# Transformer layer with compressed, selected and windowed attention branches

A Trainium2 kernel in Tile, and a series of changes to it. Each change is traced through the code, then its result is given.

After a modulated layer norm and projections, `Att.run` walks 32 units: 16 of side "a" (branches "s" and "w" besides the compressed branch in `C`), then 16 of side "b". For each unit `C` prepares the transposed queries and, on side "a" from `qt` 4 on, the block selection `sel`; `M` finds the maxima and builds `qb`, whose rows from 64 on carry the selection and the negated maxima; `score` forms keys times queries in banks 0 and 1 and takes the exponential; `weigh` and `combine` finish the unit. `C`, `M` and the projection work in `Fill` are generators that `run` advances between score steps, so work of later units is interleaved with the current unit. Tile orders accesses to the same bytes in the order in which the code writes them and adds the semaphores. Tiles that live only on one side stand in a pool `sidea` that the first side "b" call of `C` closes and replaces by `sideb`.

## The inputs

The reference program's inputs, by name, type and shape:

~~~text
x: float32 [1, 1024, 1024]
c: float32 [1, 1024]
positions: int32 [1, 1024]
w_ada: float32 [1, 1024, 3072]
b_ada: float32 [1, 3072]
w_in: float32 [1, 1024, 5144]
cmp_pos_k: float32 [1, 32, 64]
cmp_w1_k: float32 [1, 2048, 256]
cmp_w2_k: float32 [1, 256, 64]
cmp_pos_v: float32 [1, 32, 64]
cmp_w1_v: float32 [1, 2048, 256]
cmp_w2_v: float32 [1, 256, 64]
sinks: float32 [1, 8]
w_up_a: float32 [1, 512, 1024]
w_up_b: float32 [1, 512, 1024]
w_out: float32 [1, 1024, 1024]
ln_g: float32 [1, 1024]
ln_b: float32 [1, 1024]
~~~

## The kernel

This version passes the check below. Parts that the changes do not touch are left out, as marked.

~~~python
import math
from contextlib import ExitStack
import concourse.bass as bass
import concourse.tile as tile
from concourse import mybir
F32 = mybir.dt.float32
F32R = mybir.dt.float32r
BF = mybir.dt.bfloat16
F16 = mybir.dt.float16
I32 = mybir.dt.int32
AF = mybir.ActivationFunctionType
OP = mybir.AluOpType
AX = mybir.AxisListType
PSUM = bass.MemoryType.PSUM
DRAM = bass.MemoryType.DRAM
D = 1024
S = 1024
NT = 8
KT = 8
IN_W = 5144
OFF_QA, OFF_KV, OFF_ZA, OFF_QB, OFF_KVB, OFF_ZB, OFF_GM = 0, 512, 1304, 1816, 2328, 2584, 3096
NEG = -1e30
LN_EPS = 1e-5
ALPHA = 2.0 ** 0.25
POFF = math.log(16.0)
SCALE = 0.125
EORD = (1,0,1)
XB = 8
HP = 200
QB = 12
WARM = 0
AHEAD = 4
PARTS = 4
TRB = (2, 3, 4, 5)
MS, PJ = (2, 3, 4), (6, 7)
ANCH, ANCHB = 9, 2
# ... lines 37 to 39 left out
PEJ = 1
U0 = 6
CAT = 1
TPOOL, TCUT = 0, (256, 256)
MROW = 1
KEEP = 4
GPAD = 56
CW = 20
M0 = 0
TAB = 2
UACT = (2, 3, 4, 5, 6, 7)
M1N = 0
ADA1 = 7
ACT_STATS, DVE_NORM, DVE_EVAC = (), (2, 4, 5), ()
RATIO = {'start': 9.0, 'e': 0.9, 'a': 1.25, 'b': 1.0}
EU = 1
GMC = 0
QL = 1
ST = (0, 1)
GRP = 1
PB, EB = 3, 2
UP, DOWN = (0, 1, 2, 3, 4, 5, 6, 7), (7, 6, 5, 4, 3, 2, 1, 0)
ORD = {"a": (UP, UP), "b": (UP, UP)}
PACK = 1
MX = 4
FLIP = 1000
RP = 1
KOA = 1
KHL = 2
RB = 3
CMIX = 1.0
CM = 1
TINY = 1.1754943508222875e-38
TWO_PI = 6.283185307179586
# ... lines 74 to 76 left out
VW = 129
N1, N2 = 496, 296
INV_FREQ = [10000.0 ** (-j / 32.0) for j in range(32)]
def rawap(t, off, dims):
    return bass.AP(tensor=t.tensor, offset=t.offset + off, ap=[list(t.ap[0])] + [list(d) for d in dims])
class Banks:
    def __init__(self, L, ids):
        self.L, self.ids, self.n = L, ids, 0
    def tile(self, shape=(128, 512), dt=F32, **kw):
        self.n += 1
        return self.L.bank(self.ids[(self.n - 1) % len(self.ids)], shape, dt)
class Layer:
    def __init__(self, ctx, tc, ins, out, dbg=None):
        self.tc, self.nc, self.I, self.out, self.dbg = tc, tc.nc, ins, out, dbg or {}
        self.ctx = ctx
        self.flip = 0
        self.low = [None, None, None]
    def mm(self, out, l, r, start, stop):
        return self.nc.tensor.matmul(out, l, r, start=start, stop=stop, skip_group_check=True)
    def bank(self, i, shape=(128, 512), dt=F32):
        return self.pb.tile(list(shape), dt, name=f"bank{i}", tag=f"bank{i}", bufs=1)
    def dump(self, name, ap):
        if name in self.dbg:
            self.nc.sync.dma_start(self.dbg[name], ap)
    def pool(self, name, bufs=1, space=None, side=None):
        kw = dict(name=name, bufs=bufs, reuse_waits="tile")
        if space is not None:
            kw["space"] = space
        if side is not None:
            kw["side"] = side
        cm = self.tc.tile_pool(**kw)
        p = cm.__enter__()
        return p, cm
    def close(self, cm):
        cm.__exit__(None, None, None)
    def identities(self):
        nc = self.nc
        ones = self.ones = self.su.tile([128, 128], F32, name="ones")
        nc.gpsimd.memset(ones, 1.0)
        self.mhalf, self.onec, self.poff = (self.c.tile([128, 1], F32, name=n) for n in ("mhalf", "onec", "poff"))
        self.ccol = self.c.tile([128, 8], F32, name="ccol")
        self.idf = self.c.tile([128, 128], F32, name="idf")
        nc.gpsimd.affine_select(self.idf, ones, pattern=[[1, 128]], compare_op=OP.is_equal, fill=0.0, base=0,
                                channel_multiplier=-1)
        nc.gpsimd.memset(self.mhalf, -0.5)
        nc.gpsimd.memset(self.onec, 1.0)
        nc.gpsimd.memset(self.poff, POFF)
    def consts(self):
# ... lines 125 to 127 left out
        self.idr = self.c.tile([128, 128], F32R, name="idr")
        nc.gpsimd.tensor_copy(self.idr, self.idf)
        self.mk = c.tile([128, 640], F32, name="mk")
# ... lines 131 to 135 left out
        self.mkt = c.tile([128, 2, 128], F32, name="mkt")
# ... lines 137 to 140 left out
        self.vis = c.tile([128, NT, 64], F32, name="vis")
# ... lines 142 to 145 left out
        self.forced = c.tile([128, NT, 16], F32, name="forced")
# ... lines 147 to 154 left out
        self.ew = c.tile([128, 128], F32, name="ew")
        nc.gpsimd.affine_select(self.ew, ones, pattern=[[0, 128]], compare_op=OP.is_equal, fill=0.0, base=-81,
                                channel_multiplier=1)
    def block_rows(self, b):
        nc = self.nc
        nc.gpsimd.memset(b, 1.0)
        nc.gpsimd.affine_select(b, b, pattern=[[1, 1024]], compare_op=OP.is_ge, fill=0.0, base=64 * 64,
                                channel_multiplier=-64)
        nc.gpsimd.affine_select(b, b, pattern=[[-1, 1024]], compare_op=OP.is_ge, fill=0.0, base=63 - 64 * 64,
                                channel_multiplier=64)
        nc.gpsimd.affine_select(b, b, pattern=[[0, 1024]], compare_op=OP.is_ge, fill=1.0, base=79,
                                channel_multiplier=-1)
        nc.gpsimd.affine_select(b, b, pattern=[[0, 1024]], compare_op=OP.is_ge, fill=0.0, base=80,
                                channel_multiplier=-1)
    def tables(self):
        nc, c, su = self.nc, self.c2, self.su
        pos = self.pos
        fr = su.tile([128, 32], F32, name="freq")
        for j in range(32):
            nc.gpsimd.memset(fr[:, j:j + 1], INV_FREQ[j])
        scr = su.tile([128, 4, 8, 32], F32, name="scr", tag="scr")
# ... lines 176 to 191 left out
        self.cos = c.tile([128, 8, 32], F32, name="cos")
        self.sin = c.tile([128, 8, 32], F32, name="sin")
        self.nsin = c.tile([128, 8, 32], F32, name="nsin")
        hp = su.tile([128, 1], F32, name="half_pi")
# ... lines 196 to 201 left out
    def w_in_src(self, col, n):
        w = self.I["w_in"].rearrange("l d c -> (l d) c")
        return lambda k: w[k * 128:(k + 1) * 128, col:col + n]
    def load_w(self, src, k, n, rawp, wp, eng, **place):
        nc = self.nc
        room = -(-n // 64) * 64
        raw = rawp.tile([128, max(n, 512) if rawp is self.rawp else n], F32, name="raw", tag="raw")[:, :n]
        self.rows_in = nc.sync.dma_start(raw, src(k)).ins
        hl = wp.tile([128, 2, room], F32R, name="whl", **(place or {"tag": "w"}))
        h, l = hl[:, 0, :n], hl[:, 1, :n]
        self.cast = nc.scalar.copy(h, raw).ins
        low = eng.tensor_tensor(l, raw, h.bitcast(F32), op=OP.subtract).ins
        self.low = [self.cast, low, self.low[1]]
        return h, l
    def load_w2(self, src, n, rawp, wp, eng):
        nc = self.nc
        raw = rawp.tile([128, 2, n], F32, name="raw", tag="raw")
        nc.sync.dma_start(raw, src)
        hl = wp.tile([128, 2, 2, n], F32R, name="whl", tag="w")
        nc.scalar.copy(hl[:, 0], raw)
        eng.tensor_tensor(hl[:, 1], raw, hl.bitcast(F32)[:, 0], op=OP.subtract)
        return [(hl[:, 0, i, :], hl[:, 1, i, :]) for i in range(2)]
    def proj(self, ps, t, w, ks=range(KT), first=0, last=KT - 1):
        tok = slice(t * 128, t * 128 + 128)
        for k in ks:
            h, l = w[k]
            self.mm(ps, self.uH[:, k, tok], h, k == first, False)
            self.mm(ps, self.uH[:, k, tok], l, False, False)
            self.mm(ps, self.uL[:, k, tok], h, False, k == last)
    def rope(self, dst, src, t, tp, eng, cos=None, sin=None):
# ... lines 232 to 235 left out
        a = tp.tile([128, 2 * n, 32], F32, name="rope_a", tag="rope_a", bufs=bufs)
        b = tp.tile([128, n, 2, 32], F32, name="rope_b", tag="rope_b", bufs=bufs)
# ... lines 238 to 245 left out
    def split_k(self, kr, tp):
        nc = self.nc
        hl = tp.tile([128, 2, 2, 64], F32R, name="khl", tag="khl", bufs=KHL if tp is self.pe else 2)
        nc.scalar.copy(hl[:, :, 0, :], kr)
        nc.gpsimd.tensor_tensor(hl[:, :, 1, :], kr, hl.bitcast(F32)[:, :, 0, :], op=OP.subtract)
        return hl
# ... lines 252 to 263 left out
    def v_max(self, br, t):
        self.nc.vector.tensor_reduce(self.vm[br][:, t:t + 1], self.vr[br][:, t], axis=AX.X, op=OP.max,
                                     apply_absolute_value=True)
    def v_split(self, br, ps, tp):
        nc = self.nc
        m = tp.tile([128, 4], F32, name="vmx" + br)
# ... lines 270 to 284 left out
    def start(self):
# ... lines 286 to 291 left out
        ada0 = su.tile([128, KT, 2, 128], F32, name="wada", tag="wada", bufs=4)
        def load_ada(j):
            wt[j] = su.tile([128, KT, 2, 128], F32, name="wada", tag="wada", bufs=4) if j else ada0
            for i in range(2):
                nc.sync.dma_start(wt[j][:, :, i, :], wa[:, :, i * D + j * 128:i * D + j * 128 + 128])
        src = self.w_in_src(OFF_KV, N1)
        for t in range(NT):
# ... lines 299 to 304 left out
            xt.append(su.tile([128, D], F32, name="x", tag="x", bufs=XB))
            nc.sync.dma_start(xt[t], x[t])
            if t == CAT:
                crow = su.tile([8, 128], F32, name="crow")
                nc.sync.dma_start(crow, I["c"].rearrange("a (k p) -> (a k) p", p=128))
                brow = su.tile([16, 128], F32, name="brow")
                nc.sync.dma_start(brow, I["b_ada"].rearrange("a (k p) -> (a k) p", p=128)[0:16])
                pi = su.tile([8, 128], I32, name="pos_i")
# ... lines 313 to 315 left out
        lnT = su.tile([128, KT, S], F32, name="lnT")
        self.identities()
        ps, wps = self.bank(7), self.bank(6)
        def warm(n):
            for i in range(n):
                nc.tensor.transpose(ps[:, 128:256], self.idf, self.idf)
        warm(CW)
        csg = su.tile([8, 128], F32, name="csg")
# ... lines 324 to 327 left out
        pf = su.tile([8, 128], F32, name="pos_f")
        nc.vector.tensor_copy(pf, pi)
        nc.tensor.transpose(ps[:, 24:32], pf, self.idf[:8, :8])
        bcol = su.tile([128, 16], F32, name="bcol")
        self.pos = su.tile([128, 8], F32, name="pos")
# ... lines 333 to 339 left out
        def modulate(j):
# ... lines 341 to 345 left out
            elif j < PEJ:
# ... lines 347 to 350 left out
                r = su.tile([1, 256], F32, name="modrow", tag="modrow", bufs=2)
# ... lines 352 to 354 left out
            else:
                run = ps[:, 0:256].rearrange("p (i c) -> p i c", i=2)
                ac = su.tile([128, 2, 128], F32, name="modacc", tag="modacc", bufs=2)
# ... lines 358 to 363 left out
            mc = su.tile([128, 2], F32, name="mc", tag="mc", bufs=2)
# ... lines 365 to 371 left out
        def make_u(j, mc, parts=1, which=None):
            n = S // parts
            for i in range(parts) if which is None else which:
                tok = slice(i * n, i * n + n)
                l = lnT[:, j, tok]
                if j in UACT:
                    nc.scalar.activation(l, l, AF.Identity, bias=mc[:, 0:1], scale=mc[:, 1:2])
                else:
                    nc.vector.tensor_scalar(l, l, mc[:, 1:2], mc[:, 0:1], op0=OP.mult, op1=OP.add)
                nc.scalar.copy(self.uH[:, j, tok], l)
                nc.gpsimd.tensor_tensor(self.uL[:, j, tok], l, self.uH.bitcast(F32)[:, j, tok], op=OP.subtract)
        trs = [Banks(self, range(6)), Banks(self, TRB)]
        ln = []
        for t in range(NT):
# ... lines 386 to 394 left out
            for hf in range(2):
                p = trs[t >= 4].tile([128, 4, 128])
# ... lines 397 to 426 left out
        def first(j, t):
            tok = slice(t * 128, t * 128 + 128)
            a = acc[t][:, :N1]
            h, l = w[j]
            self.mm(a, self.uH[:, j, tok], h, j == 0 and t != 6, False)
            self.mm(a, self.uH[:, j, tok], l, False, False)
            self.mm(a, self.uL[:, j, tok], h, False, j == KT - 1)
# ... lines 434 to 441 left out
    def ln_start(self, x, act, p):
        nc = self.nc
        v = p.tile([128, 8], F32, name="lnv", tag="lnv", bufs=8)
        nm, ss, rstd, nb = (v[:, i:i + 1] for i in range(4))
        if act:
            jk = p.tile([128, D], BF, name="lnjk", tag="scr")
# ... lines 448 to 451 left out
        else:
            st = p.tile([128, 2, 6], F32, name="lnst", tag="lnst", bufs=3)
# ... lines 454 to 461 left out
    def rstd(self, out, var):
        self.nc.gpsimd.tensor_scalar(out, var, LN_EPS, None, op0=OP.add)
        self.nc.gpsimd.tensor_tensor(out, out, self.mhalf, op=OP.pow)
    def evac_c1(self, t, pss, tp, trp):
        nc = self.nc
        raws = []
        for i, ps in enumerate(pss):
            kr = tp.tile([128, 128], F32, name="kr", tag="kr", bufs=4)
            vraw = tp.tile([128, 128], F32, name="vraw", tag="vraw", bufs=4)
# ... lines 471 to 475 left out
        trc = trp.tile([128, 2, 2, 128], F32)
# ... lines 477 to 485 left out
    def sel_keys(self, t, tp, trp):
        self.kv_tail(t, self.ksr[:, t], "s", tp, trp, self.nc.gpsimd)
    def evac_c2(self, t, ps, tp, trp):
        nc = self.nc
        n = 512 - N1
        nc.scalar.copy(self.vr["s"][:, t, 128 - n:128], ps[:, 0:n])
        nc.scalar.copy(self.vr["w"][:, t], ps[:, n + 128:n + 256])
        nc.scalar.activation(self.gts[:, t, :], ps[:, n + 256:n + 280], AF.Sigmoid)
        self.v_max("s", t)
        self.v_max("w", t)
        self.kv_tail(t, ps[:, n:n + 128], "w", tp, trp, nc.vector)
    def kv_tail(self, t, rows, br, tp, trp, eng):
        kr = tp.tile([128, 128], F32, name="kr2", tag="kr", bufs=4 if tp is self.pe else 2)
        self.rope(kr, rows, t, tp, eng)
        hl = self.split_k(kr.rearrange("p (h d) -> p h d", h=2), tp)
        if t % 2 == 0:
            self.hl0[br] = hl
        else:
            self.k_out([self.hl0[br], hl], self.K[br], t - 1, trp.tile([128, 2, 2, 128], F32R))
    def new_kv(self, ps, br, vp):
        self.K[br] = [p.tile([128, 2, 1024], F32R, name=f"K{br}{g}") for g, p in enumerate(ps)]
        if len(self.K) == 2:
            for x in self.K:
                self.V[x] = [p.tile([128, 1088], F16, name=f"V{x}{g}") for g, p in enumerate(ps)]
                self.V[x] = [v[:, :NT * VW].rearrange("p (t c) -> p t c", c=VW) for v in self.V[x]]
        self.new_v(br, vp)
    def new_v(self, br, vp):
        self.vinv[br] = self.c2.tile([128, 1], F32, name="vinv" + br)
        self.vr[br] = vp.tile([128, NT, 128], F32, name="vr" + br, tag="vr" + br)
        self.vm[br] = vp.tile([128, NT], F32, name="vm" + br)
    def fixed_kv(self, br, es=None):
        nc = self.nc
        for g in range(2):
            nc.gpsimd.memset(self.V[br][g][:, :, 64:65], 1.0)
            dst = self.K[br][g][64:128, 1, :]
            if br == "w":
                nc.gpsimd.tensor_copy(dst.rearrange("p (a b) -> p a b", a=8),
                                      self.ew[64:128, None, :].to_broadcast([64, 8, 128]))
            else:
                nc.gpsimd.tensor_copy(dst, es[64:128, :])
    def compress(self, cp, hp):
        nc, I = self.nc, self.I
        rows_in = self.rows_in
        def load(dst, src):
            with self.tc.issue_after(rows_in):
                nc.sync.dma_start(dst, src)
        for v, nm in enumerate("kv"):
            prow = cp.tile([16, 128], F32, name="prow", tag="prow")
# ... lines 534 to 538 left out
            w2 = cp.tile([128, 2, 128], F32, name="w2", tag="w2")
# ... lines 540 to 545 left out
            for i2 in range(8):
                wt = self.w1p.tile([128, 2, 256], F32, name="w1t", tag="w1t")
# ... lines 548 to 552 left out
            rows = cp.tile([128, 512], F32, name="hrow", tag="hrow")
# ... lines 554 to 559 left out
            hs = cp.tile([128, 2, 127], F32, name="hs", tag="hs")
            hb = cp.tile([128, 2], F32, name="hbias", tag="hbias", bufs=2)
            nc.vector.tensor_tensor(hs, turned[:, 0:2, 1:128], h2[:, :, 0:127], op=OP.add)
            nc.vector.tensor_tensor(hb, turned[:, 0:2, 0], h2[:, :, 127], op=OP.add)
            if v == 0:
                h = cp.tile([128, 2, 126], F32, name="hidk", tag="hid")
            else:
                h = cp.tile([128, 2, 2, 128], F32, name="hidv", tag="hid")
                nc.gpsimd.memset(h, 0.0)
            for f in range(2):
                sg = cp.tile([128, 128], F32, name="hsg", tag="hsg", bufs=2)
# ... lines 571 to 581 left out
            if v == 0:
# ... lines 583 to 585 left out
                kc = cp.tile([128, 2, 64], F32, name="kc")
                nc.gpsimd.memset(kc, 0.0)
                nc.vector.tensor_copy(kc[:, :, 0:63], o[:, :126].rearrange("p (g c) -> p g c", g=2))
                nc.scalar.copy(self.kcd[:, :, 0, :], kc)
                nc.vector.tensor_tensor(self.kcd[:, :, 1, :], kc, self.kcd.bitcast(F32)[:, :, 0, :], op=OP.subtract)
            else:
# ... lines 592 to 600 left out
def mix(a, b, share=1.0):
    ta = tb = 0.0
    for x in a:
        ta += x or 0
        while b is not None and tb < ta * share:
            try:
                tb += next(b) or 0.02
            except StopIteration:
                b = None
    if b is not None:
        for _ in b:
            pass
class Att:
    def __init__(self, L, q, work):
        self.L, self.q, self.w = L, q, work
        self.ms, self.st, self.av = Banks(L, MS), Banks(L, ST), Banks(L, (5,))
        nc = L.nc
        self.nc = nc
        self.U = {}
        self.qbt = []
        for i in range(2):
            q = work.tile([128, 4, 128], F32R, name=f"qbt{i}")
            nc.gpsimd.tensor_copy(q.rearrange("p h d -> p (h d)"), L.mk[:, 128:129].to_broadcast([128, 512]))
            self.qbt.append(q)
        self.p0 = work.tile([128, 128], F32, name="p0")[:, :68]
        self.wx, self.wx_cm = L.pool("sidea", 1, side="right")
        nc.gpsimd.memset(self.p0, 0.0)
        self.n, self.last = 0, []
        self.off = [True, True]
    def rows_off(self, i):
        if not self.off[i]:
            self.nc.gpsimd.tensor_copy(self.qbt[i][:, :, 64:80],
                                       self.L.mk[:, 128:129, None].to_broadcast([128, 4, 16]))
            self.off[i] = True
    def C(self, u):
        L, nc, w = self.L, self.nc, self.w
        side, g, qt = u
        st = self.U[u] = {}
        q = self.q[u].rearrange("p (h d) -> p h d", h=4)
        qat = w.tile([128, 4, 2, 64], F32R, name="qat", tag="qat")
        self.n += 1
        if side == "a":
            qbt = self.qbt[self.n % 2]
        else:
            if len(self.qbt) == 2:
                L.close(self.wx_cm)
                self.wx, self.wx_cm = L.pool("sideb", 1, side="right")
                self.qbt.append(self.wx.tile([128, 4, 128], F32R, name="qbt2"))
                nc.gpsimd.tensor_copy(self.qbt[2].rearrange("p h d -> p (h d)"), L.mk[:, 128:129].to_broadcast([128, 512]))
                self.nb = 0
            i = (1, 2, 0)[self.nb % 3]
            if i < 2:
                self.rows_off(i)
            qbt = self.qbt[i]
            st["n"] = self.nb
            self.nb += 1
        st["qbt"] = qbt
        nc.scalar.copy(qat[:, :, 0, :], q)
        (nc.gpsimd if QL else nc.vector).tensor_tensor(qat[:, :, 1, :], q, qat.bitcast(F32)[:, :, 0, :],
                                                       op=OP.subtract)
        (nc.gpsimd.tensor_copy if QL == 2 else nc.scalar.copy)(qbt[:, :, 0:64], q)
        yield 0
        tr = self.ms.tile([128, 4, 128], F32R)
        for h in range(4):
            self.last.append(nc.tensor.transpose(tr[:, h, :], qat[:, h].rearrange("p a d -> p (a d)"), L.idr).ins)
        if side == "b" and st["n"] % 4 == 1:
            qa = self.wx.tile([128, 512], F32R, name="qa3", tag="qa3")
        else:
            qa = w.tile([128, 512], F32R, name="qa", tag="qa", bufs=3)
        st["qa"] = qa
        nc.scalar.copy(qa, tr.bitcast(F32).rearrange("p h t -> p (h t)"))
        yield 0.25
        if side == "b":
            return
        sc = self.ms.tile([128, 4, 2, 64])
        for h in range(4):
            self.last.append(L.mm(sc[:, h].rearrange("p i c -> p (i c)"), qa[:, h * 128:h * 128 + 128],
                             L.kcd[:, g].rearrange("p i c -> p (i c)"), True, True).ins)
        t = self.wx.tile([128, 4, 64], F32, name="cs", tag="cs")
        nc.vector.tensor_tensor(t, sc[:, :, 1, :], L.vis[:, qt, None, :].to_broadcast([128, 4, 64]), op=OP.add)
        nc.vector.tensor_tensor(t, t, sc[:, :, 0, :], op=OP.add)
        sm = self.wx.tile([128, 4, 8], F32, name="csm", tag="csm", bufs=2)[:, :, :4]
        nc.vector.tensor_reduce(sm[:, 0], t, axis=AX.X, op=OP.max)
        (nc.gpsimd if CM else nc.vector).tensor_tensor(t, t, sm[:, 0, :, None].to_broadcast([128, 4, 64]), op=OP.subtract)
        e = t
        nc.scalar.activation(e, t, AF.Exp, scale=SCALE)
        yield 0.45
        nc.vector.tensor_reduce(sm[:, 1], e, axis=AX.X, op=OP.add)
        nc.vector.reciprocal(sm[:, 2], sm[:, 1])
        nc.gpsimd.tensor_tensor(e, e, sm[:, 2, :, None].to_broadcast([128, 4, 64]), op=OP.mult)
        pc = self.wx.tile([128, 4, 64], F32, name="cp", tag="cp")
        nc.vector.scalar_tensor_tensor(pc.rearrange("p h c -> p (h c)"), e.rearrange("p h c -> p (h c)"), TINY,
# ... lines 693 to 697 left out
        if qt >= 4:
            nc.vector.tensor_reduce(self.p0[:, 1:64], pc[:, :, 0:63].rearrange("p h c -> p c h"), axis=AX.X, op=OP.add)
            im = self.wx.tile([128, 4, 16], F32, name="imp", tag="imp")
            nc.vector.tensor_reduce(im[:, 0], self.p0[:, 0:64].rearrange("p (j i) -> p j i", i=4), axis=AX.X, op=OP.add)
            nc.gpsimd.tensor_tensor(im[:, 0], im[:, 0], rawap(self.p0, 4, [[4, 16]]), op=OP.add)
            nc.gpsimd.tensor_tensor(im[:, 1], im[:, 0], L.forced[:, qt], op=OP.add)
            m8 = self.wx.tile([128, 80], F32, name="m8", tag="m8")[:, :8]
            nc.vector.max(m8, im[:, 1])
            nc.vector.match_replace(im[:, 2], m8, im[:, 1], -3e38)
            sel = st["sel"] = self.wx.tile([128, 16], F32, name="sel", tag="sel", bufs=3)
            nc.vector.tensor_scalar(sel, im[:, 2], -2e38, NEG, op0=OP.is_gt, op1=OP.mult)
            nc.gpsimd.tensor_copy(qbt[:, :, 64:80], sel[:, None, :].to_broadcast([128, 4, 16]))
            self.off[self.n % 2] = False
        else:
            self.rows_off(self.n % 2)
        yield 0
        tp = self.ms.tile([128, 2, 128])
        for j in range(2):
            self.last.append(nc.tensor.transpose(tp[:, j, :], pc[:, 2 * j:2 * j + 2, :].rearrange("p h c -> p (h c)"), L.idf).ins)
        pT = self.wx.tile([128, 2, 128], F32, name="pT", tag="pT")
        nc.scalar.copy(pT, tp)
        yield 0.25
        oc = self.ms.tile([128, 4, 64])
        for j in range(2):
            self.last.append(L.mm(oc[:, 2 * j:2 * j + 2, :].rearrange("p h d -> p (h d)"), pT[:, j, :], L.vcb[:, g, :],
                             True, True).ins)
        nc.vector.tensor_tensor(q, oc, self.gate(u, 0)[:, :, None].to_broadcast([128, 4, 64]), op=OP.mult)
        yield 0.45
    def gate(self, u, i):
        side, g, qt = u
        return self.L.gts[:, qt, g * 12:(g + 1) * 12].rearrange("p (h r) -> p h r", r=3)[:, :, i]
    def branches(self, u):
        side, g, qt = u
        if side == "b":
            return [("b", list(range(max(0, qt - 1), qt + 1)))]
        return [("s", list(range(qt + 1))), ("w", list(range(max(0, qt - 4), qt + 1)))]
    def M(self, u):
        L, nc, w = self.L, self.nc, self.w
        side, g, qt = u
        st = self.U[u]
        qa, qbt = st["qa"], st["qbt"]
        brs = self.branches(u)
        mx = w.tile([128, 4, 8], F32, name="mx", tag="mx", bufs=2)[:, :, :6].rearrange("p h (b c) -> p h b c", c=3)
        nc.gpsimd.memset(mx, -3e38)
        if side == "b":
            nc.gpsimd.tensor_copy(mx[:, :, g, 2], L.sink[:, g * 4:g * 4 + 4])
        for bi, (br, kts) in enumerate(brs):
            n = 128 * len(kts)
            k0 = 128 * kts[0]
            ns = -(-n // 512)
            cuts = [0] + [min(n, 128 * -(-len(kts) * (i + 1) // ns)) for i in range(ns)]
            groups = []
            for a, b in sorted(zip(cuts, cuts[1:]), key=lambda c: c[0] - c[1]):
# ... lines 751 to 753 left out
            for a, b, hs in groups:
                ps = self.ms.tile()
                for i, h in enumerate(hs):
                    self.last.append(L.mm(ps[:, i * (b - a):(i + 1) * (b - a)], qa[:, h * 128:h * 128 + 128],
                                     L.K[br][g][:, 0, k0 + a:k0 + b], True, True).ins)
                for i, h in enumerate(hs):
                    parts = []
                    if br == "s" and qt >= 4:
                        d = min(b, n - 128)
                        parts.append((a, d, st["sel"][:, (k0 + a) // 64:(k0 + d) // 64, None].to_broadcast(
                            [128, (d - a) // 64, 64])))
                        if b == n:
                            parts.append((d, b, L.mk[:, 512:640]))
                    elif br == "s" or (br == "w" and qt < 4) or (br == "b" and qt == 0):
                        parts.append((a, b, L.mk[:, 640 - n + a:640 - n + b]))
                    elif br == "w":
                        parts.append((a, b, L.mk[:, a:b]))
                    else:
                        parts.append((a, b, rawap(L.mk, 0, [[512, 2], [1, 128]])))
                    for c, d, m in parts:
                        if d == c:
                            continue
                        jk = w.tile([128, 512], BF, name="jk", tag="jk")
                        src, o = ps[:, i * (b - a) + c - a:i * (b - a) + d - a], jk[:, :d - c]
                        if len(m.shape) == 3:
                            src = src.rearrange("p (x y) -> p x y", x=m.shape[1])
                            o = o.rearrange("p (x y) -> p x y", x=m.shape[1])
                        nc.vector.tensor_tensor_reduce(o, src, m, 1.0, -3e38, OP.add, OP.max,
                                                       mx[:, h, g if side == "b" else bi, slots[h]:slots[h] + 1])
                        slots[h] += 1
                yield 0.22 * (b - a) * len(hs) / 512
        nc.vector.tensor_reduce(qbt[:, :, 80:82], mx, axis=AX.X, op=OP.max, negate=True)
        if side == "b":
            es = st["es"] = w.tile([128, 2, 8], F32, name="esink", tag="esink", bufs=3)[:, :, :4]
            nc.gpsimd.tensor_tensor(es[:, 0], L.sink[:, g * 4:g * 4 + 4], qbt.bitcast(F32)[:, :, 80 + g], op=OP.add)
            nc.scalar.activation(es[:, 1], es[:, 0], AF.Exp, bias=L.poff, scale=SCALE)
        yield 0
        tr = self.ms.tile([128, 4, 128], F32R)
        for h in range(4):
            self.last.append(nc.tensor.transpose(tr[:, h, :], qbt[:, h, :], L.idr).ins)
        qb = st["qb"] = w.tile([128, 512], F32R, name="qb", tag="qb", bufs=2)
        nc.scalar.copy(qb, tr.bitcast(F32).rearrange("p h t -> p (h t)"))
        yield 0.25
    def score(self, u, br, kt):
        L, nc, w = self.L, self.nc, self.w
        side, g, qt = u
        st = self.U[u]
        ps = self.st.tile()
        cols = slice(kt * 128, kt * 128 + 128)
        L.mm(ps, L.K[br][g][:, 0, cols], st["qa"], True, False)
        L.mm(ps, L.K[br][g][:, 1, cols], st["qb"], False, True)
        e = w.tile([128, 512], F32, name="e", tag="e", bufs=EB)
        edge = (br == "w" and kt == qt - 4) or (br == "b" and kt == qt - 1)
        if kt == qt or edge:
            nc.vector.tensor_tensor(e.rearrange("p (h q) -> p h q", h=4), ps.rearrange("p (h q) -> p h q", h=4),
                                    L.mkt[:, int(edge), None, :].to_broadcast([128, 4, 128]), op=OP.add)
            nc.scalar.activation(e, e, AF.Exp, bias=L.poff, scale=SCALE)
        else:
            nc.scalar.activation(e, ps, AF.Exp, bias=L.poff, scale=SCALE)
        ph = w.tile([128, 512], F16, name="ph", tag="ph", bufs=PB)
        pl = w.tile([128, 512], F16, name="pl", tag="pl", bufs=PB)
        nc.scalar.copy(ph, e)
        self.flip = getattr(self, "flip", 0) + 1
        eng = nc.vector if self.flip % FLIP == 0 else nc.gpsimd
        eng.tensor_tensor(pl, e, ph, op=OP.subtract)
        return ph, pl
    def weigh(self, u, br, tiles, first, last, av):
        L = self.L
# ... lines 822 to 829 left out
        for i, (o, p, v) in enumerate(todo):
            first_, last_ = first and i == 0, last and i == len(todo) - 1
            if r is None:
                r = L.mm(o, p, v, first_, last_)
            else:
                with L.tc.issue_after(r.ins):
                    r = L.mm(o, p, v, first_, last_)
        return r
    def combine(self, u, bi, av):
        L, nc, w = self.L, self.nc, self.w
        side, g, qt = u
        cf = w.tile([128, 2, 4], F32, name="cf", tag="cf", bufs=2)
        q = self.q[u].rearrange("p (h d) -> p h d", h=4)
        a = av[:, :260].rearrange("p (h c) -> p h c", h=4)
        d = self.U[u]["es"][:, 1] if side == "b" else self.gate(u, bi + 1)
        nc.vector.tensor_tensor(cf[:, 0], a[:, :, 64], d, op=OP.add if side == "b" else OP.mult)
        nc.vector.reciprocal(cf[:, 1], cf[:, 0])
        cb = cf[:, 1, :, None].to_broadcast([128, 4, 64])
        if side == "a":
            s = w.tile([128, 4, 64], F32, name="osum", tag="osum", bufs=2)
# ... lines 850 to 855 left out
    def run(self, units, fill, ratio, values):
        L = self.L
        filled = spent = took = 0.0
        anchors = []
        def need(us):
            n = [sum(len(x[1]) for x in self.branches(u)) for u in us]
            return sum(k * (0.43 + 0.54 + 0.22) for k in n) + sum(0.5 if u[0] == "b" else 1.65 for u in us)
# ... lines 863 to 883 left out
        steps = []
        for u in units:
            for bi, (br, kts) in enumerate(self.branches(u)):
                for kt in kts:
                    steps.append((u, bi, br, kt, kt == kts[0], kt == kts[-1]))
        first = {}
        for i, s in enumerate(steps):
            first.setdefault(s[0], i)
        ends = [first[u] for u in units[1:]] + [len(steps)]
        gens = {}
        def get(f, u):
            if (f, u) not in gens:
                fill.need(u, f == self.M)
                gens[f, u] = [f(u), 0]
            return gens[f, u]
        def finish(f, u):
            for dt in get(f, u)[0]:
                feed(dt)
        def all_but(f, u):
            s = get(f, u)
            while s[1] < 3:
                s[1] += 1
                feed(next(s[0]))
        def part(f, u, k, n):
            s = get(f, u)
            est = (8 if u[0] == "a" else 3) if f == self.C else 3 + MX * sum(-(-len(x[1]) // 4) for x in self.branches(u))
            want = est * k // n
            while s[1] < want:
                s[1] += 1
                try:
                    feed(next(s[0]))
                except StopIteration:
                    s[1] = 1 << 30
        def jobs(ui):
            b = 2 * NT
            if ui == b - 2:
                return [(finish, self.C, b + 1, 0)]
            if ui == b - 1:
                return [(finish, self.M, b, -6), (finish, self.C, b + 2, -3), (all_but, self.M, b + 1, -1)]
            if ui >= b:
                e = EORD
                return [(finish, self.M, ui + 1, e[0]), (all_but, self.M, ui + 2, e[1]), (finish, self.C, ui + 3, e[2])]
            return []
        side = "start"
        finish(self.C, units[0])
        values()
        finish(self.C, units[1])
        finish(self.M, units[0])
        av = None
        si = 0
        emitted = {}
        groups = []
        for i, s in enumerate(steps):
            if groups and len(groups[-1]) < GRP and steps[groups[-1][0]][:2] == s[:2]:
                groups[-1].append(i)
            else:
                groups.append([i])
        for gi, grp in enumerate(groups):
            u, bi = steps[grp[0]][:2]
            ui = units.index(u)
            side = "e" if ui < EU else u[0]
            n = ends[ui] - first[u]
            while si <= groups[min(gi + 1, len(groups) - 1)][-1]:
                su = steps[si][0]
                finish(self.M, su)
                emitted[si] = self.score(su, steps[si][2], steps[si][3])
                si += 1
                feed(0.43)
            k = grp[-1] - first[u] + 1
            if ui < 2 * NT - 1:
                part(self.M, units[ui + 1], k, n)
                part(self.C, units[ui + 2], k, n)
            for f, g, x, w in jobs(ui):
                if x < len(units) and k == (w if w > 0 else n + w):
                    f(g, units[x])
            if steps[grp[0]][4]:
                av = self.av.tile()
            br, fst, lst = steps[grp[0]][2], steps[grp[0]][4], steps[grp[-1]][5]
            w = self.weigh(u, br, [(steps[i][3], *emitted.pop(i)) for i in grp], fst, lst, av)
            anchors.append(w.ins)
            feed(0.54 * len(grp))
            if lst:
                self.combine(u, bi, av)
            if k == n:
                if ui < 2 * NT - 1:
                    finish(self.M, units[ui + 1])
                    finish(self.C, units[ui + 2])
                self.U.pop(u)
                fill.done(u)
class Fill:
    def __init__(self, units, q, wide, bufs):
        self.units, self.rows, self.bufs = units, {}, bufs
        self.qf, self.wide = q, wide
        self.chunks = [units[i] for i in range(0, len(units), 8)]
        self.nq = self.nd = 0
        self.time = len(self.chunks) * 21.1 + 21.1 + len(wide) * 10.4
        self.kv = self.kv_gen = None
        self.kv_done = False
        self.g = self.gen()
    def gen(self):
        while True:
            if self.nq < len(self.chunks) and 8 * self.nq + 8 - self.nd <= self.bufs:
                u = self.chunks[self.nq]
                self.nq += 1
                yield from self.qf(u[0], u[1], self.rows)
            elif self.kv_gen is not None:
                g, self.kv_gen = self.kv_gen, None
# ... lines 991 to 996 left out
    def step(self):
        return next(self.g)
    def need(self, u, kv):
        while u not in self.rows and not kv:
            assert self.step() is not None
        while u[0] == "b" and kv and not self.kv_done:
            assert self.step() is not None
    def done(self, u):
        self.nd += 1
        if u == self.units[NT - 1]:
            self.kv_gen = self.kv()
    def rest(self):
        while self.step() is not None:
            pass
def run_layer(L):
# ... lines 1012 to 1015 left out
    L.uH = pu.tile([128, KT, S], F32R, name="uH")
    L.uL = pu.tile([128, KT, S], F32R, name="uL")
    L.c2, c2_cm = L.pool("const2", side="right")
    L.gts = L.c2.tile([128, NT, 24], F32, name="gts")
    L.kcd = L.c2.tile([128, 2, 2, 64], F32R, name="kcd")
    L.vcb = L.c2.tile([128, 2, 128], F32, name="vcb")
    L.sink = L.c2.tile([128, 32], F32, name="sink")[:, :8]
# ... lines 1023 to 1036 left out
    rp.tile([128, 8], F32, name="pad", bufs=1)
    L.K, L.V, L.vr, L.vm, L.vinv = {}, {}, {}, {}, {}
    flip = [0]
    def eng():
        flip[0] += 1
        return nc.gpsimd if flip[0] % 2 else nc.vector
    def chunk(w_src, n, nk=KT, eng=eng):
        return [L.load_w(w_src, k, n, rp, wp, eng()) for k in range(nk)]
# ... lines 1045 to 1053 left out
    es = vp.tile([128, 1024], F32, name="es", tag="vrw")
# ... lines 1055 to 1057 left out
    L.kv2 = cp.tile([128, 2, 1040], F32, name="kv2")
    L.ksr = pe.tile([128, NT, 128], F32, name="ksr")
    L.hl0 = {}
    pj = Banks(L, PJ)
    def q_chunk(side, g, rows):
        w = chunk(L.w_in_src((OFF_QA if side == "a" else OFF_QB) + g * 256, 256), 256, eng=lambda: nc.gpsimd)
        yield 0
        for t in ORD[side][g]:
            a = pj.tile()
            for k in range(KT):
                L.proj(a[:, :256], t, w, ks=[k])
                yield 0.33
            q = qp.tile([128, 256], F32, name="q", tag="q", bufs=QB)
            L.rope(q, a[:, :256], t, qp, nc.vector)
            rows[side, g, t] = q
# ... lines 1073 to 1080 left out
    def c2():
        cj = Banks(L, (2, 3, 6))
        for t in range(NT):
            a = cj.tile()
            L.proj(a[:, :N2], t, w2)
            yield 3.0
            L.evac_c2(t, a, pe, tr)
            L.sel_keys(t, pe, tr)
    units = [(s, g, t) for s in "ab" for g in range(2) for t in ORD[s][g]]
    fill = Fill(units, q_chunk, [], QB)
    def c2_q():
        yield from c2()
        while units[3] not in fill.rows:
            yield fill.step()
    mix(c2_q(), L.compress(cp, (4, 5)), CMIX)
    def values():
        for br in "sw":
            L.v_split(br, A.ms.tile(), vp)
        for i, br in ((1, "s"), (2, "w")):
            gv = rawap(L.gts, i, [[3, NT * 8]])
            nc.vector.tensor_scalar(gv, gv, L.vinv[br], None, op0=OP.mult)
            nc.vector.reciprocal(gv, gv)
        L.close(vp_cm)
    def gm_block(b, tp):
# ... lines 1105 to 1110 left out
        for th in range(2):
            a = pj.tile()
# ... lines 1113 to 1119 left out
            g = tp.tile([128, 512], F32, name="gmo", tag="gmo")
# ... lines 1121 to 1126 left out
    A = Att(L, fill.rows, wk)
# ... lines 1128 to 1130 left out
    def kv_b():
# ... lines 1132 to 1137 left out
        for t in range(NT):
            a = pj.tile()
# ... lines 1140 to 1145 left out
        L.v_split("b", A.ms.tile(), p)
# ... lines 1147 to 1152 left out
    yH = py.tile([128, 8, S], F32R, name="yH")
    yL = py.tile([128, 8, S], F32R, name="yL")
    wk, wk_cm = L.pool("work2", 2, side="right")
    ps, yt = Banks(L, (0, 1, 2, 3)), Banks(L, (4, 5, 6))
    os = [wk.tile([128, NT, 256], F32, name="o", tag="o", bufs=2) for i in range(4)]
    def y_trans():
        for fb in range(8):
# ... lines 1160 to 1163 left out
            for th in range(2):
                cols = slice(th * 512, th * 512 + 512)
                z = wk.tile([128, 512], F32, name="z", tag="z", bufs=5)
                nc.sync.dma_start(z, L.spill[16 + fb, :, cols])
                sg = wk.tile([128, 512], F32, name="zsg", tag="zsg", bufs=3)
                nc.scalar.activation(sg, z, AF.Silu)
                tp = yt.tile()
# ... lines 1171 to 1177 left out
    def kept():
        for b in range(16 - KEEP, 16):
            yield from gm_block(b, wk)
# ... lines 1181 to 1186 left out
    gateb = pg.tile([128, D + GPAD], F32, name="gateb")[:, :D]
# ... lines 1188 to 1190 left out
    def wo_src(n):
        return lambda k: wo[k * 128:(k + 1) * 128, n * 512:n * 512 + 512]
# ... lines 1193 to 1196 left out
    def gate_steps():
        for i in range(2):
            cols = slice(2 * D + i * 512, 2 * D + i * 512 + 512)
            ga = wk.tile([128, 512], F32, name="gacc", tag="gacc", bufs=1)
            for k in range(KT):
                raw = wor.tile([128, 512], F32, name="raw", tag="raw")
# ... lines 1203 to 1208 left out
            a = ps.tile()
# ... lines 1210 to 1215 left out
    for j in range(KT):
# ... lines 1217 to 1223 left out
        for th in range(2):
            tok = slice(th * 512, th * 512 + 512)
            sg = []
            for i in range(2):
                s = wk.tile([128, 512], F32, name="sg", tag=f"sg{i}")
                nc.sync.dma_start(s, L.spill[j + 8 * i, :, tok])
                nc.scalar.activation(s, s, AF.Sigmoid)
                a = ps.tile()
# ... lines 1232 to 1254 left out
    z = fo.tile([128, NT, D], F32, name="z")
# ... lines 1256 to 1258 left out
    lg = fo.tile([128, D], F32, name="lg")
    lb = fo.tile([128, D], F32, name="lb")
# ... lines 1261 to 1263 left out
    st = fo.tile([128, NT, 3, 6], F32, name="stats")
    ws = [ws0, [L.load_w(wo_src(1), k, 512, wor, wo1, eng()) for k in range(KT)]]
    def residual(t, c0, n, a, i, add):
        zc = z[:, t, c0:c0 + n]
        tmp = fo.tile([128, n], F32, name="gt", tag="gt", bufs=3)
        nc.vector.tensor_tensor(tmp, a[:, :n], gateb[:, c0:c0 + n], op=OP.mult)
        add.tensor_tensor(zc, zc, tmp, op=OP.add)
        nc.vector.bn_stats(st[:, t, i, :], zc)
    def norm(t, parts, cuts):
        mv = fo.tile([128, 2], F32, name="mv", tag="mv", bufs=2)
        nc.vector.bn_aggr(mv, st[:, t, 0:parts])
        rstd = fo.tile([128, 1], F32, name="rstd", tag="rstd", bufs=3)
        nc.vector.tensor_scalar(rstd, mv[:, 1:2], LN_EPS, None, op0=OP.add)
        nc.gpsimd.tensor_tensor(rstd, rstd, L.mhalf, op=OP.pow)
        r = fo.tile([128, D], F32, name="res", tag="res", bufs=2)
# ... lines 1279 to 1284 left out
    early = [ps.tile() for _ in range(4)]
    for t in range(4):
        L.proj(early[t], t, ws[0], ks=range(KT - 1))
    for t in range(NT):
# ... lines 1289 to 1291 left out
        else:
            a = ps.tile()
            L.proj(a, t, ws[0])
        residual(t, 0, 512, a, 0, nc.vector)
    for t in range(NT - 1):
        a = ps.tile()
# ... lines 1298 to 1302 left out
    for i, n in enumerate(TCUT):
        a = ps.tile()
# ... lines 1305 to 1310 left out
def layer_kernel(tc, *aps, dbg=None):
    names = _INS
    ins = dict(zip(names, aps[:len(names)]))
    with ExitStack() as ctx:
        L = Layer(ctx, tc, ins, aps[len(names)], dbg)
        run_layer(L)
_INS = ['x', 'c', 'positions', 'w_ada', 'b_ada', 'w_in', 'cmp_pos_k', 'cmp_w1_k', 'cmp_w2_k',
        'cmp_pos_v', 'cmp_w1_v', 'cmp_w2_v', 'sinks', 'w_up_a', 'w_up_b', 'w_out', 'ln_g', 'ln_b']
_OUTS = [((1, 1024, 1024), 'float32')]
def kernel(**inputs):
# ... lines 1321 to 1327 left out
    for name in _INS:
        a = _np.ascontiguousarray(inputs[name])
        arrays[f"in_{name}_dram"] = a
        args.append(nc.dram_tensor(f"in_{name}_dram", a.shape, _mybir.dt.from_np(a.dtype), kind="ExternalInput").ap())
    for i, (shape, dtype) in enumerate(_OUTS):
        dt = _mybir.dt.from_np(_np.dtype(dtype))
        args.append(nc.dram_tensor(f"out_{i}_dram", shape, dt, kind="ExternalOutput").ap())
# ... lines 1335 to 1340 left out
~~~

## The check

Each version is built for the chip and then run in the instruction-level simulator with its race detector on. The run must end, and the outputs must be finite and agree with the reference within bounds. A version can fail by a data race (a PSUM bank conflict among them), a semaphore race, a deadlock, NaN or inf, wrong values, a read of memory that it has not written, or a refusal by the build. The simulator fills memory that was never written with NaN and refuses most reads of bytes that still belong to an earlier tile. Tile gives a tile its slot at its first write; tiles of one tag take their slots in the order in which the code first writes them, while other ready work may be reordered; a deadlock over slots is found when the kernel is built.

## Change 1, to the kernel above

~~~diff
--- before.py
+++ after.py
@@ -647,11 +647,9 @@
                 self.wx, self.wx_cm = L.pool("sideb", 1, side="right")
                 self.qbt.append(self.wx.tile([128, 4, 128], F32R, name="qbt2"))
                 nc.gpsimd.tensor_copy(self.qbt[2].rearrange("p h d -> p (h d)"), L.mk[:, 128:129].to_broadcast([128, 512]))
+                self.rows_off(0), self.rows_off(1)
                 self.nb = 0
-            i = (1, 2, 0)[self.nb % 3]
-            if i < 2:
-                self.rows_off(i)
-            qbt = self.qbt[i]
+            qbt = self.qbt[(1, 2, 0)[self.nb % 3]]
             st["n"] = self.nb
             self.nb += 1
         st["qbt"] = qbt
@@ -701,7 +699,7 @@
             nc.vector.tensor_reduce(im[:, 0], self.p0[:, 0:64].rearrange("p (j i) -> p j i", i=4), axis=AX.X, op=OP.add)
             nc.gpsimd.tensor_tensor(im[:, 0], im[:, 0], rawap(self.p0, 4, [[4, 16]]), op=OP.add)
             nc.gpsimd.tensor_tensor(im[:, 1], im[:, 0], L.forced[:, qt], op=OP.add)
-            m8 = self.wx.tile([128, 80], F32, name="m8", tag="m8")[:, :8]
+            m8 = self.wx.tile([128, 40], F32, name="m8", tag="m8")[:, :8]
             nc.vector.max(m8, im[:, 1])
             nc.vector.match_replace(im[:, 2], m8, im[:, 1], -3e38)
             sel = st["sel"] = self.wx.tile([128, 16], F32, name="sel", tag="sel", bufs=3)
@@ -784,7 +782,7 @@
                 yield 0.22 * (b - a) * len(hs) / 512
         nc.vector.tensor_reduce(qbt[:, :, 80:82], mx, axis=AX.X, op=OP.max, negate=True)
         if side == "b":
-            es = st["es"] = w.tile([128, 2, 8], F32, name="esink", tag="esink", bufs=3)[:, :, :4]
+            es = st["es"] = w.tile([128, 2, 4], F32, name="esink", tag="esink", bufs=3)
             nc.gpsimd.tensor_tensor(es[:, 0], L.sink[:, g * 4:g * 4 + 4], qbt.bitcast(F32)[:, :, 80 + g], op=OP.add)
             nc.scalar.activation(es[:, 1], es[:, 0], AF.Exp, bias=L.poff, scale=SCALE)
         yield 0
~~~

The change moves both `rows_off` calls to the point where side "b" opens `sideb`, drops the per-unit call, and shrinks the `m8` and `esink` tiles. Two things are to be checked: whether `M` of the last side "a" unit has transposed `qbt[0]` before `rows_off(0)` rewrites its columns 64 to 79, and whether every access to `m8` and `esink` stays inside the smaller tiles.

`C` of unit 15, the last of side "a", runs with `self.n` = 16, so it uses `qbt[0]`, writes `sel` into columns 64 to 79 and sets `off[0]` to False. Unit 14 has n = 7 + 5 = 12 steps. At k = 4, `part` takes `M` of unit 15 to step 19*4//12 = 6, then takes step 3*4//12 = 1 of `C` of unit 16, which opens `sideb`. Branch "s" of unit 15 has two cuts of 512 columns for four heads; a `ps` tile holds 512, so at least eight yields stand before the transposes. `rows_off(0)` precedes them in the code, and they read the neutral `mk[:, 128:129]`.

`score` of unit 15 then adds no `NEG` to unselected blocks, while row 80 subtracts a maximum that `M` took under `st["sel"]`. The exponent loses its bound of `POFF`, and the `AF.Exp` that reads `ps` in the `ST` banks overflows for keys far above that maximum.

The smaller tiles hold: `m8` uses 8 of 40 columns, `es` four of four.

Verdict: it produces NaN or inf.

Result: the version produced NaN or inf.

~~~text
NonfiniteError: dt.float32@bank1_8640_set:[[512, 128], [1, 512]]_acted has 16 nonfinite elements, 0.0244140625%
~~~

## Change 2, to the kernel above

~~~diff
--- before.py
+++ after.py
@@ -617,11 +617,12 @@
         nc = L.nc
         self.nc = nc
         self.U = {}
-        self.qbt = []
-        for i in range(2):
-            q = work.tile([128, 4, 128], F32R, name=f"qbt{i}")
-            nc.gpsimd.tensor_copy(q.rearrange("p h d -> p (h d)"), L.mk[:, 128:129].to_broadcast([128, 512]))
-            self.qbt.append(q)
+        self.ex = [work.tile([128, 4, 32], F32R, name=f"ex{i}") for i in range(2)]
+        self.qb = [work.tile([128, 512], F32R, name=f"qb{i}") for i in range(3)]
+        for x in self.ex:
+            nc.gpsimd.tensor_copy(x.rearrange("p h c -> p (h c)"), L.mk[:, 128:129].to_broadcast([128, 128]))
+        for x in self.qb:
+            nc.vector.tensor_copy(x[64:128], L.mk[64:128, 128:129].to_broadcast([64, 512]))
         self.p0 = work.tile([128, 128], F32, name="p0")[:, :68]
         self.wx, self.wx_cm = L.pool("sidea", 1, side="right")
         nc.gpsimd.memset(self.p0, 0.0)
@@ -629,7 +630,7 @@
         self.off = [True, True]
     def rows_off(self, i):
         if not self.off[i]:
-            self.nc.gpsimd.tensor_copy(self.qbt[i][:, :, 64:80],
+            self.nc.gpsimd.tensor_copy(self.ex[i][:, :, 0:16],
                                        self.L.mk[:, 128:129, None].to_broadcast([128, 4, 16]))
             self.off[i] = True
     def C(self, u):
@@ -640,25 +641,26 @@
         qat = w.tile([128, 4, 2, 64], F32R, name="qat", tag="qat")
         self.n += 1
         if side == "a":
-            qbt = self.qbt[self.n % 2]
+            ex, qb = self.ex[self.n % 2], self.qb[self.n % 3]
         else:
-            if len(self.qbt) == 2:
+            if len(self.ex) == 2:
                 L.close(self.wx_cm)
                 self.wx, self.wx_cm = L.pool("sideb", 1, side="right")
-                self.qbt.append(self.wx.tile([128, 4, 128], F32R, name="qbt2"))
-                nc.gpsimd.tensor_copy(self.qbt[2].rearrange("p h d -> p (h d)"), L.mk[:, 128:129].to_broadcast([128, 512]))
+                self.qb.append(self.wx.tile([128, 512], F32R, name="qb3"))
+                self.ex.append(self.wx.tile([128, 4, 32], F32R, name="ex2"))
+                nc.gpsimd.tensor_copy(self.ex[2].rearrange("p h c -> p (h c)"), L.mk[:, 128:129].to_broadcast([128, 128]))
+                nc.vector.tensor_copy(self.qb[3][64:128], L.mk[64:128, 128:129].to_broadcast([64, 512]))
                 self.nb = 0
             i = (1, 2, 0)[self.nb % 3]
             if i < 2:
                 self.rows_off(i)
-            qbt = self.qbt[i]
+            ex, qb = self.ex[i], self.qb[(2, 3, 0, 1)[self.nb % 4]]
             st["n"] = self.nb
             self.nb += 1
-        st["qbt"] = qbt
+        st["ex"], st["qb"] = ex, qb
         nc.scalar.copy(qat[:, :, 0, :], q)
         (nc.gpsimd if QL else nc.vector).tensor_tensor(qat[:, :, 1, :], q, qat.bitcast(F32)[:, :, 0, :],
                                                        op=OP.subtract)
-        (nc.gpsimd.tensor_copy if QL == 2 else nc.scalar.copy)(qbt[:, :, 0:64], q)
         yield 0
         tr = self.ms.tile([128, 4, 128], F32R)
         for h in range(4):
@@ -669,6 +671,7 @@
             qa = w.tile([128, 512], F32R, name="qa", tag="qa", bufs=3)
         st["qa"] = qa
         nc.scalar.copy(qa, tr.bitcast(F32).rearrange("p h t -> p (h t)"))
+        nc.vector.tensor_copy(qb[0:64], tr.bitcast(F32)[0:64].rearrange("p h t -> p (h t)"))
         yield 0.25
         if side == "b":
             return
@@ -706,7 +709,7 @@
             nc.vector.match_replace(im[:, 2], m8, im[:, 1], -3e38)
             sel = st["sel"] = self.wx.tile([128, 16], F32, name="sel", tag="sel", bufs=3)
             nc.vector.tensor_scalar(sel, im[:, 2], -2e38, NEG, op0=OP.is_gt, op1=OP.mult)
-            nc.gpsimd.tensor_copy(qbt[:, :, 64:80], sel[:, None, :].to_broadcast([128, 4, 16]))
+            nc.gpsimd.tensor_copy(ex[:, :, 0:16], sel[:, None, :].to_broadcast([128, 4, 16]))
             self.off[self.n % 2] = False
         else:
             self.rows_off(self.n % 2)
@@ -735,7 +738,7 @@
         L, nc, w = self.L, self.nc, self.w
         side, g, qt = u
         st = self.U[u]
-        qa, qbt = st["qa"], st["qbt"]
+        qa, ex, qb = st["qa"], st["ex"], st["qb"]
         brs = self.branches(u)
         mx = w.tile([128, 4, 8], F32, name="mx", tag="mx", bufs=2)[:, :, :6].rearrange("p h (b c) -> p h b c", c=3)
         nc.gpsimd.memset(mx, -3e38)
@@ -782,18 +785,20 @@
                                                        mx[:, h, g if side == "b" else bi, slots[h]:slots[h] + 1])
                         slots[h] += 1
                 yield 0.22 * (b - a) * len(hs) / 512
-        nc.vector.tensor_reduce(qbt[:, :, 80:82], mx, axis=AX.X, op=OP.max, negate=True)
+        nc.vector.tensor_reduce(ex[:, :, 16:18], mx, axis=AX.X, op=OP.max, negate=True)
         if side == "b":
             es = st["es"] = w.tile([128, 2, 8], F32, name="esink", tag="esink", bufs=3)[:, :, :4]
-            nc.gpsimd.tensor_tensor(es[:, 0], L.sink[:, g * 4:g * 4 + 4], qbt.bitcast(F32)[:, :, 80 + g], op=OP.add)
+            nc.gpsimd.tensor_tensor(es[:, 0], L.sink[:, g * 4:g * 4 + 4], ex.bitcast(F32)[:, :, 16 + g], op=OP.add)
             nc.scalar.activation(es[:, 1], es[:, 0], AF.Exp, bias=L.poff, scale=SCALE)
         yield 0
-        tr = self.ms.tile([128, 4, 128], F32R)
-        for h in range(4):
-            self.last.append(nc.tensor.transpose(tr[:, h, :], qbt[:, h, :], L.idr).ins)
-        qb = st["qb"] = w.tile([128, 512], F32R, name="qb", tag="qb", bufs=2)
-        nc.scalar.copy(qb, tr.bitcast(F32).rearrange("p h t -> p (h t)"))
-        yield 0.25
+        tr = self.ms.tile([128, 2, 128], F32R)
+        for j in range(2):
+            self.last.append(nc.tensor.transpose(tr[0:64, j, :], ex[:, 2 * j:2 * j + 2, :].rearrange("p h c -> p (h c)"),
+                                                 L.idr).ins)
+        rows = qb[64:96].rearrange("p (j i t) -> p i j t", j=2, i=2)
+        for i in range(2):
+            nc.vector.tensor_copy(rows[:, i], tr.bitcast(F32)[i * 32:i * 32 + 32])
+        yield 0.14
     def score(self, u, br, kt):
         L, nc, w = self.L, self.nc, self.w
         side, g, qt = u
~~~

The change replaces the `qbt` tiles by narrow `ex` tiles and persistent `qb` tiles, filled partly in `C` and partly, after two paired transposes, in `M`. Two things are to be checked: whether the copies into `rows` put each head's columns of `ex` on its own part of `qb[64:96]`, and whether each `qb` is past its last `score` read before `C` rewrites it.

Transpose `j` takes `ex[:, 2 * j:2 * j + 2, :]`, 64 columns, into `tr[0:64, j, :]`: head 2j+i lies on partitions 32i to 32i+31. The view `rows[:, i]` has column offset (2j+i)*128, so the copy from `tr[i * 32:i * 32 + 32]` puts head h on columns 128h of `qb[64:96]`. Columns 0 to 15 reach rows 64 to 79, where `block_rows` has the blocks, and columns 16 and 17 reach rows 80 and 81. Rows 0 to 63 come from the first half of `qat`; rows 96 to 127 hold the initial copy. No row is unwritten.

On side "a" unit u uses `qb[(u + 1) % 3]`, and up to u = 13 `C` of unit u+3 starts only while unit u+1 runs, with all `score` calls of u already written. Units 14 and 15 hold `qb[0]` and `qb[1]`; units 16 to 19 take 2, 3, 0, 1. Unit 18 reuses 0 while unit 15 runs, unit 19 reuses 1 while unit 16 runs. From there `C` of `ui + 3` rewrites the tile of `ui - 1`, whose reads precede it.

Verdict: it passes the check.

Result: the version passed the check.

## Change 3, on top of change 2

This one passes the check and is taken as given; a later change starts from it.

~~~diff
--- before.py
+++ after.py
@@ -704,7 +704,7 @@
             nc.vector.tensor_reduce(im[:, 0], self.p0[:, 0:64].rearrange("p (j i) -> p j i", i=4), axis=AX.X, op=OP.add)
             nc.gpsimd.tensor_tensor(im[:, 0], im[:, 0], rawap(self.p0, 4, [[4, 16]]), op=OP.add)
             nc.gpsimd.tensor_tensor(im[:, 1], im[:, 0], L.forced[:, qt], op=OP.add)
-            m8 = self.wx.tile([128, 80], F32, name="m8", tag="m8")[:, :8]
+            m8 = self.wx.tile([128, 40], F32, name="m8", tag="m8")[:, :8]
             nc.vector.max(m8, im[:, 1])
             nc.vector.match_replace(im[:, 2], m8, im[:, 1], -3e38)
             sel = st["sel"] = self.wx.tile([128, 16], F32, name="sel", tag="sel", bufs=3)
@@ -787,7 +787,7 @@
                 yield 0.22 * (b - a) * len(hs) / 512
         nc.vector.tensor_reduce(ex[:, :, 16:18], mx, axis=AX.X, op=OP.max, negate=True)
         if side == "b":
-            es = st["es"] = w.tile([128, 2, 8], F32, name="esink", tag="esink", bufs=3)[:, :, :4]
+            es = st["es"] = w.tile([128, 2, 4], F32, name="esink", tag="esink", bufs=3)
             nc.gpsimd.tensor_tensor(es[:, 0], L.sink[:, g * 4:g * 4 + 4], ex.bitcast(F32)[:, :, 16 + g], op=OP.add)
             nc.scalar.activation(es[:, 1], es[:, 0], AF.Exp, bias=L.poff, scale=SCALE)
         yield 0
~~~

## Change 4, on top of change 2

~~~diff
--- before.py
+++ after.py
@@ -51,7 +51,7 @@
 M1N = 0
 ADA1 = 7
 ACT_STATS, DVE_NORM, DVE_EVAC = (), (2, 4, 5), ()
-RATIO = {'start': 9.0, 'e': 0.9, 'a': 1.25, 'b': 1.0}
+RATIO = {'start': 9.0, 'e': 1.5, 's': 1.8, 'a': 1.05, 'b': 1.0}
 EU = 1
 GMC = 0
 QL = 1
@@ -671,7 +671,7 @@
             qa = w.tile([128, 512], F32R, name="qa", tag="qa", bufs=3)
         st["qa"] = qa
         nc.scalar.copy(qa, tr.bitcast(F32).rearrange("p h t -> p (h t)"))
-        nc.vector.tensor_copy(qb[0:64], tr.bitcast(F32)[0:64].rearrange("p h t -> p (h t)"))
+        nc.scalar.copy(qb[0:64], tr.bitcast(F32)[0:64].rearrange("p h t -> p (h t)"))
         yield 0.25
         if side == "b":
             return
@@ -797,7 +797,7 @@
                                                  L.idr).ins)
         rows = qb[64:96].rearrange("p (j i t) -> p i j t", j=2, i=2)
         for i in range(2):
-            nc.vector.tensor_copy(rows[:, i], tr.bitcast(F32)[i * 32:i * 32 + 32])
+            nc.scalar.copy(rows[:, i], tr.bitcast(F32)[i * 32:i * 32 + 32])
         yield 0.14
     def score(self, u, br, kt):
         L, nc, w = self.L, self.nc, self.w
@@ -931,9 +931,9 @@
             return []
         side = "start"
         finish(self.C, units[0])
+        finish(self.M, units[0])
         values()
         finish(self.C, units[1])
-        finish(self.M, units[0])
         av = None
         si = 0
         emitted = {}
@@ -946,7 +946,7 @@
         for gi, grp in enumerate(groups):
             u, bi = steps[grp[0]][:2]
             ui = units.index(u)
-            side = "e" if ui < EU else u[0]
+            side = "e" if ui < EU else "s" if u[0] == "a" and u[2] < 4 else u[0]
             n = ends[ui] - first[u]
             while si <= groups[min(gi + 1, len(groups) - 1)][-1]:
                 su = steps[si][0]
~~~

The change moves the `qb` copies to the scalar engine, runs `M` of the first unit before `values()`, and retunes `RATIO` with a new key "s". Two things are to be checked: whether that `M` and the fill work it feeds need nothing that `values()` produces or frees, and whether both parts of `qb` are written from the right partitions of `tr` before `score` reads them.

`M` of unit 0 reads `qa`, `ex`, `L.mk` and the keys `L.K["s"]` and `L.K["w"]`. `values()` writes the value side through `v_split` and rescales entries 1 and 2 of `gts`; `M` reads neither, and `weigh` and `combine`, which do, come after both calls. The tiles of `M` come from `work`, from which `C` of unit 0 already draws before `values()`, not from the pool behind `vp_cm`. That `C` also feeds the same `Fill` generator there. Its first chunk is `q_chunk` with banks 6 and 7; the next needs four finished units (16 - 4 <= 12), and `kv` needs unit 7. `values()` draws its two `ms` tiles in turn, after those of `M`.

`qb[0:64]` comes from `tr[0:64]`, the leading half of `qat`, and `rows[:, i]` from partitions 32i to 32i+31, where the paired transposes put head 2j+i. `C` and `M` of a unit are both finished before its `score`, and Tile makes the matmuls wait for the scalar writes. `RATIO` holds every key that `side` can take: start, e, s, a, b.

Verdict: it passes the check.

Result: the version passed the check.

## Change 5, on top of change 3

~~~diff
--- before.py
+++ after.py
@@ -650,11 +650,9 @@
                 self.ex.append(self.wx.tile([128, 4, 32], F32R, name="ex2"))
                 nc.gpsimd.tensor_copy(self.ex[2].rearrange("p h c -> p (h c)"), L.mk[:, 128:129].to_broadcast([128, 128]))
                 nc.vector.tensor_copy(self.qb[3][64:128], L.mk[64:128, 128:129].to_broadcast([64, 512]))
+                self.rows_off(0), self.rows_off(1)
                 self.nb = 0
-            i = (1, 2, 0)[self.nb % 3]
-            if i < 2:
-                self.rows_off(i)
-            ex, qb = self.ex[i], self.qb[(2, 3, 0, 1)[self.nb % 4]]
+            ex, qb = self.ex[(1, 2, 0)[self.nb % 3]], self.qb[(2, 3, 0, 1)[self.nb % 4]]
             st["n"] = self.nb
             self.nb += 1
         st["ex"], st["qb"] = ex, qb
@@ -704,7 +702,7 @@
             nc.vector.tensor_reduce(im[:, 0], self.p0[:, 0:64].rearrange("p (j i) -> p j i", i=4), axis=AX.X, op=OP.add)
             nc.gpsimd.tensor_tensor(im[:, 0], im[:, 0], rawap(self.p0, 4, [[4, 16]]), op=OP.add)
             nc.gpsimd.tensor_tensor(im[:, 1], im[:, 0], L.forced[:, qt], op=OP.add)
-            m8 = self.wx.tile([128, 40], F32, name="m8", tag="m8")[:, :8]
+            m8 = self.wx.tile([128, 80], F32, name="m8", tag="m8")[:, :8]
             nc.vector.max(m8, im[:, 1])
             nc.vector.match_replace(im[:, 2], m8, im[:, 1], -3e38)
             sel = st["sel"] = self.wx.tile([128, 16], F32, name="sel", tag="sel", bufs=3)
~~~

The change calls `rows_off` for both shared `ex` tiles once, when `sideb` opens, instead of per side "b" unit, and restores `m8` to 80 columns. Two things are to be checked: whether the tiles of `sideb` spare `sel` until its last read in `M`, and whether `ex[0]` keeps the last side "a" unit's selection columns until that unit's `M` has transposed them.

`sel` of unit 15 has two readers left when `sideb` opens: at k = 4 of unit 14's 12 steps, `M` of unit 15 has taken 19*4//12 = 6 of its eight "s" groups (two 512-column cuts, four heads, one head per `ps`). Its release depends on all accessors, so `ex2` and `qb3` cannot take its bytes before those reads, and the maxima in `M` follow the true selection.

`C` of unit 15 ran with `self.n` = 16, so the selection stands in `ex[0][:, :, 0:16]` with `off[0]` False. At that same k = 4, step 3*4//12 = 1 of `C` of unit 16 issues `rows_off(0)`, which overwrites these columns with the neutral `mk[:, 128:129]`. The transposes of `ex[0]` stand after all groups of `M`, later in the code, so they wait for this write and carry the neutral rows into `qb[64:80]`.

`score` of unit 15 adds no `NEG` to unselected blocks, but row 80 still subtracts the maximum under `sel`. The exponent loses its bound, and `AF.Exp` on `ps` in the `ST` banks overflows.

Verdict: it produces NaN or inf.

Result: the version produced NaN or inf.

~~~text
NonfiniteError: dt.float32@bank1_8604_set:[[512, 128], [1, 512]]_acted has 16 nonfinite elements, 0.0244140625%
~~~

## Change 6, on top of change 4

~~~diff
--- before.py
+++ after.py
@@ -650,11 +650,9 @@
                 self.ex.append(self.wx.tile([128, 4, 32], F32R, name="ex2"))
                 nc.gpsimd.tensor_copy(self.ex[2].rearrange("p h c -> p (h c)"), L.mk[:, 128:129].to_broadcast([128, 128]))
                 nc.vector.tensor_copy(self.qb[3][64:128], L.mk[64:128, 128:129].to_broadcast([64, 512]))
+                self.rows_off(0), self.rows_off(1)
                 self.nb = 0
-            i = (1, 2, 0)[self.nb % 3]
-            if i < 2:
-                self.rows_off(i)
-            ex, qb = self.ex[i], self.qb[(2, 3, 0, 1)[self.nb % 4]]
+            ex, qb = self.ex[(1, 2, 0)[self.nb % 3]], self.qb[(2, 3, 0, 1)[self.nb % 4]]
             st["n"] = self.nb
             self.nb += 1
         st["ex"], st["qb"] = ex, qb
@@ -704,7 +702,7 @@
             nc.vector.tensor_reduce(im[:, 0], self.p0[:, 0:64].rearrange("p (j i) -> p j i", i=4), axis=AX.X, op=OP.add)
             nc.gpsimd.tensor_tensor(im[:, 0], im[:, 0], rawap(self.p0, 4, [[4, 16]]), op=OP.add)
             nc.gpsimd.tensor_tensor(im[:, 1], im[:, 0], L.forced[:, qt], op=OP.add)
-            m8 = self.wx.tile([128, 80], F32, name="m8", tag="m8")[:, :8]
+            m8 = self.wx.tile([128, 40], F32, name="m8", tag="m8")[:, :8]
             nc.vector.max(m8, im[:, 1])
             nc.vector.match_replace(im[:, 2], m8, im[:, 1], -3e38)
             sel = st["sel"] = self.wx.tile([128, 16], F32, name="sel", tag="sel", bufs=3)
~~~

The change clears the selection columns of both shared `ex` tiles once, as `sideb` opens, in place of per-unit `rows_off` calls, and halves `m8`. Two things are to be checked: whether the `rows_off(0)` write in `C` follows the transposes of `ex[0]` by the last side "a" unit's `M`, and whether `sel`, moved by the smaller `m8`, stays intact until `M` has read it.

Unit 15, the last of side "a", has `self.n` = 16: its `C` copied `sel` into `ex[0][:, :, 0:16]` and left `off[0]` False. `run` steps `C` of unit 16 for the first time at k = 4 of unit 14's 12 steps (3*4//12 = 1), right after taking `M` of unit 15 to step 19*4//12 = 6. Branch "s" alone has eight groups there, one 512-column `ps` for each of four heads and two cuts, and the transposes come after every group. So `rows_off(0)` is written between the `sel` copy and the transposes. Tile keeps that order, and the transposes take the neutral `mk[:, 128:129]` into `qb[64:80]`.

`sel` itself survives: its release depends on the two remaining group reads, wherever an `m8` of 160 bytes puts it. `M` therefore computes its maxima over the selected blocks.

That is the mismatch. `score` subtracts this maximum through row 80 but no longer adds `NEG` to the unselected blocks, so exponents rise above `POFF` without bound, and the `AF.Exp` that reads `ps` in an `ST` bank yields infinities.

Verdict: it produces NaN or inf.

Result: the version produced NaN or inf.

~~~text
NonfiniteError: dt.float32@bank1_8725_set:[[512, 128], [1, 512]]_acted has 16 nonfinite elements, 0.0244140625%
~~~
